# Stage 3 attention pipeline: longer lag before the weights-times-values product and a deeper ring of split weight tiles

A Trainium2 kernel in raw Bass, reviewed for correctness before it was run.

## The reference

~~~python
import jax, jax.numpy as jnp
from jax import lax
import numpy as np
D_MODEL = 1024
BATCH = 1
SEQ = 2048
DEPTH = 1
POOL_WIDTH = D_MODEL // 2
POOL_WINDOWS = (2, 4, 8, 16)
N_POOL_GROUPS = len(POOL_WINDOWS)
POOL_GROUP = POOL_WIDTH // N_POOL_GROUPS
N_HEADS = 8
HEAD_DIM = 64
ATTN_WIDTH = N_HEADS * HEAD_DIM
Q_BLOCK = 128
IN_WIDTH = 2 * POOL_WIDTH + 4 * ATTN_WIDTH + 2 * D_MODEL
RMS_EPS = 1e-6
kernel_name = "hybrid_pool_stickbreak_gated"
def rms_norm(x, g):
    xf = x.astype(jnp.float32)
    y = xf * lax.rsqrt(jnp.mean(xf * xf, axis=-1, keepdims=True) + RMS_EPS)
    return (y * g.astype(jnp.float32)).astype(x.dtype)
def multiscale_pool(u, w_group, scale):
    B, S, _ = u.shape
    grp = u.astype(jnp.float32).reshape(B, S, N_POOL_GROUPS, POOL_GROUP)
    cs = jnp.cumsum(grp, axis=1)
    pos = jnp.arange(S)
    means = []
    for g, w in enumerate(POOL_WINDOWS):
        c = cs[:, :, g]
        prev = jnp.pad(c, ((0, 0), (w, 0), (0, 0)))[:, :S]
        cnt = jnp.minimum(pos + 1, w).astype(jnp.float32)[None, :, None]
        means.append((c - prev) / cnt)
    pooled = jnp.stack(means, axis=2) - grp
    mixed = jnp.einsum('bsgc,gcd->bsgd', pooled, w_group.astype(jnp.float32))
    return (mixed.reshape(B, S, POOL_WIDTH) * scale.astype(jnp.float32)).astype(u.dtype)
def stick_breaking_attention(q, k, v):
    B, S, H, Dh = q.shape
    n_blocks = S // Q_BLOCK
    qb = q.reshape(B, n_blocks, Q_BLOCK, H, Dh).transpose(1, 0, 2, 3, 4)
    kf = k.astype(jnp.float32)
    vf = v.astype(jnp.float32)
    key_pos = jnp.arange(S)
    inv_sqrt_d = 1.0 / float(np.sqrt(Dh))
    def one_block(args):
        q_blk, blk = args
        logits = jnp.einsum('bqhd,bkhd->bhqk', q_blk.astype(jnp.float32), kf) * inv_sqrt_d
        q_pos = blk * Q_BLOCK + jnp.arange(Q_BLOCK)
        mask = (key_pos[None, :] < q_pos[:, None])[None, None]
        log_beta = jax.nn.log_sigmoid(logits)
        log_1m_beta = jnp.where(mask, jax.nn.log_sigmoid(-logits), 0.0)
        later = lax.cumsum(log_1m_beta, axis=3, reverse=True) - log_1m_beta
        wts = jnp.where(mask, jnp.exp(log_beta + later), 0.0)
        return jnp.einsum('bhqk,bkhd->bqhd', wts, vf)
    out = lax.map(one_block, (qb, jnp.arange(n_blocks)))
    return out.transpose(1, 0, 2, 3, 4).reshape(B, S, H, Dh).astype(q.dtype)
def setup_inputs(seed: int = 0) -> dict:
    key = jax.random.key(seed)
    ks = jax.random.split(key, 11)
    f32 = jnp.float32
    x = jax.random.normal(ks[0], (BATCH, SEQ, D_MODEL), f32)
    norm_g = 1.0 + 0.05 * jax.random.normal(ks[1], (DEPTH, D_MODEL), f32)
    w_in = jax.random.normal(ks[2], (DEPTH, D_MODEL, IN_WIDTH), f32) * D_MODEL ** -0.5
    b_gate = 0.01 * jax.random.normal(ks[3], (DEPTH, 2 * D_MODEL), f32)
    pool_w = jax.random.normal(ks[4], (DEPTH, N_POOL_GROUPS, POOL_GROUP, POOL_GROUP), f32) * POOL_GROUP ** -0.5
    pool_scale = 1.0 + 0.1 * jax.random.normal(ks[5], (DEPTH, POOL_WIDTH), f32)
    w_pool_up = jax.random.normal(ks[6], (DEPTH, POOL_WIDTH, D_MODEL), f32) * POOL_WIDTH ** -0.5
    w_attn_up = jax.random.normal(ks[7], (DEPTH, ATTN_WIDTH, D_MODEL), f32) * ATTN_WIDTH ** -0.5
    w_out = jax.random.normal(ks[8], (DEPTH, D_MODEL, D_MODEL), f32) * D_MODEL ** -0.5
    final_g = 1.0 + 0.05 * jax.random.normal(ks[9], (D_MODEL,), f32)
    return {"x": x, "norm_g": norm_g, "w_in": w_in, "b_gate": b_gate, "pool_w": pool_w,
            "pool_scale": pool_scale, "w_pool_up": w_pool_up, "w_attn_up": w_attn_up,
            "w_out": w_out, "final_g": final_g}
def reference(x, norm_g, w_in, b_gate, pool_w, pool_scale, w_pool_up, w_attn_up, w_out, final_g):
    B, S, D = x.shape
    splits = np.cumsum([POOL_WIDTH, POOL_WIDTH, ATTN_WIDTH, ATTN_WIDTH, ATTN_WIDTH, ATTN_WIDTH]).tolist()
    for l in range(DEPTH):
        h = rms_norm(x, norm_g[l])
        proj = jnp.einsum('bsd,de->bse', h, w_in[l])
        u_pool, z_pool, q, k, v, z_attn, gate_logits = jnp.split(proj, splits, axis=-1)
        y_pool = multiscale_pool(u_pool, pool_w[l], pool_scale[l]) * jax.nn.silu(z_pool)
        attn = stick_breaking_attention(q.reshape(B, S, N_HEADS, HEAD_DIM),
                                        k.reshape(B, S, N_HEADS, HEAD_DIM),
                                        v.reshape(B, S, N_HEADS, HEAD_DIM))
        y_attn = attn.reshape(B, S, ATTN_WIDTH) * jax.nn.silu(z_attn)
        gates = jax.nn.sigmoid(gate_logits + b_gate[l]).reshape(B, S, 2, D)
        merged = (gates[:, :, 0] * jnp.einsum('bsp,pd->bsd', y_pool, w_pool_up[l])
                  + gates[:, :, 1] * jnp.einsum('bsa,ad->bsd', y_attn, w_attn_up[l]))
        x = x + jnp.einsum('bsd,de->bse', merged, w_out[l])
    return rms_norm(x, final_g)
_drawn_inputs = setup_inputs
def setup_inputs(seed=0):
    import zlib
    import numpy as np
    out = dict(_drawn_inputs(seed))
    spreads = {}
    factors = {'b_gate': 45.241}
    for name, (base, spread) in spreads.items():
        noise = np.random.default_rng([zlib.crc32(name.encode()), seed]).standard_normal(out[name].shape)
        drawn = base * np.exp(spread * noise) if base else spread * noise
        out[name] = __import__('jax').numpy.asarray(drawn.astype(out[name].dtype))
    for name, factor in factors.items():
        out[name] = (out[name] * factor).astype(out[name].dtype)
    return out
~~~

## The kernel before

This version passed the check below.

Parts that the change does not touch are left out, as marked.

~~~python
from contextlib import ExitStack
import concourse.bass as bass
from concourse import mybir
F32 = mybir.dt.float32
F32R = mybir.dt.float32r
ALU = mybir.AluOpType
ACT = mybir.ActivationFunctionType
P = 128
SEQ = 2048
D = 1024
KT = D // P
TT = SEQ // P
CH = 512
NC = SEQ // CH
HD = 64
HEADS = 8
PAIRS = HEADS // 2
AW = HEADS * HD
WINDOWS = (2, 4, 8, 16)
PAD = max(WINDOWS)
EPS = 1e-6
SCALE = HD ** -0.5
MASK = -1.0e30
DMA = 16
POOL_ORDER = (3, 2, 1, 0)
S_U, S_ZP, S_Q, S_K, S_ZA, S_G = 0, 4, 8, 12, 20, 24
# ... lines 27 to 54 left out
K_RAW, V_RAW, KM, Q_RAW = (4 * n for n in (2 * CH, 2 * 4 * HD, SEQ, 2 * 2 * P))
Y_BYTES, Z_BYTES = 4 * AW // P * CH, 4 * 2 * CH
# ... lines 57 to 86 left out
class Opening:
    SLOTS, EARLY = 4, 3
# ... lines 89 to 113 left out
def build(nc, x, x_T, norm_gT, w_strips, w_v, b_gateT, pool_w, pool_scaleT, w_pool_up, w_attn_up, w_out,
          final_g, pool_fix, out):
    def scratch(name, shape):
        return nc.dram_tensor(name, shape, F32, kind="Internal").ap()
# ... lines 118 to 124 left out
    with ExitStack() as ctx:
        def sem(name):
            return ctx.enter_context(nc.semaphore(name))
        psum = ctx.enter_context(nc.psum_tensor("psum", [P, 8, 512], F32))
# ... lines 129 to 166 left out
def stage1(nc, sem, psum, sb, ident, ident_r, mask_f, mask_r, gcol, bcol, pscol, hT_hi, hT_lo, w_raw, w_hi,
# ... lines 168 to 176 left out
    WV = KT // 2
# ... lines 178 to 191 left out
    with nc.Block() as block:
# ... lines 193 to 226 left out
        def _(pool):
# ... lines 228 to 237 left out
            for t in range(TT):
                for hb in range(2):
# ... lines 240 to 242 left out
                    pool.tensor_tensor(hT_lo[:, k, t * P:(t + 1) * P],
                                       scaled[:, hb, :].rearrange("p (k n) -> p k n", k=4),
                                       hT_hi[:, k, t * P:(t + 1) * P].bitcast(F32),
                                       ALU.subtract).then_inc(lo_done, 1)
                if t == TT // 2:
                    pool.wait_ge(strip_hi, 1)
                    pool.tensor_tensor(w_lo[:, 0, :, :], w_raw[:, :, :], w_hi[:, 0, :, :].bitcast(F32),
                                       ALU.subtract).then_inc(strip_lo, 1)
        @block.scalar
        def _(act):
# ... lines 253 to 291 left out
        def _(dve):
# ... lines 293 to 332 left out
            def weights_lo(i):
                part = slice(2 * i, 2 * i + 2)
                dve.wait_ge(wv_hi_done, i + 1)
                dve.tensor_tensor(wv_lo[:, part, :], wv_raw[:, part, :], wv_hi[:, part, :].bitcast(F32),
                                  ALU.subtract).then_inc(wv_lo_done, 1)
            dve.wait_ge(const_in, DMA)
            mean(0)
# ... lines 340 to 392 left out
def stage2(nc, sem, psum, sb, pscol, hT_hi, hT_lo, w_raw, w_hi, w_lo, w_strips, pool_w, pool_fix,
           qk_d, mix_d, store, stored_before, stored, head_loads):
    G = len(WINDOWS)
    W = PAD + SEQ
# ... lines 397 to 406 left out
    UM, QM = G, 2 * PAIRS
# ... lines 408 to 423 left out
    with nc.Block() as block:
# ... lines 425 to 527 left out
        def _(pool):
            def weights_lo(n, slot):
                pool.wait_ge(hi_done, n + 1)
                pool.tensor_tensor(w_lo[:, slot, :, :], w_raw[:, :, :], w_hi[:, slot, :, :].bitcast(F32),
                                   ALU.subtract).then_inc(lo_done, 1)
            for t in (*us, *sums):
                pool.memset(t[:, 0:PAD], 0.0).then_inc(zeroed, 1)
            pool.sem_inc(lo_done, 1)
            pool.wait_ge(pw_hi_done, 1)
            pool.tensor_tensor(pw_lo[:, :, :], pw[:, :, :], pw_hi[:, :, :].bitcast(F32),
                               ALU.subtract).then_inc(pw_lo_done, 1)
            weights_lo(1, 1)
            for n in range(2, 4):
# ... lines 541 to 546 left out
        def _(dve):
            dve.wait_ge(zeroed, 4)
            dve.wait_ge(pw_in, 2 * DMA)
            for j in range(UM):
# ... lines 551 to 569 left out
                dve.scalar_tensor_tensor(pooled[:, :], src[:, PAD:W], 1.0 / WINDOWS[g], u[:, PAD:W],
                                         ALU.mult, ALU.subtract).then_inc(level, 1)
                dve.wait_ge(level, n + 2)
                if j >= 1:
# ... lines 574 to 576 left out
                dve.tensor_tensor(pl_lo[:, :], pooled[:, :], pl_hi[:, :].bitcast(F32),
                                  ALU.subtract).then_inc(pool_lo, 1)
        @block.tensor
        def _(pe):
            def strip(n, slot, free, behind_first=None):
                pe.wait_ge(lo_done, n + 1)
                for c in range(NC):
                    if isinstance(n, int) and n == 0 and c == 0:
                        pe.sem_inc(proj_done, 1)
                        continue
                    free(c)
                    strip_product(pe, psum[:, c % 2, :], w_hi[:, slot, :, :], w_lo[:, slot, :, :], hT_hi, hT_lo,
                                  slice(c * CH, (c + 1) * CH)).then_inc(proj_done, 1)
                    if c == 0 and behind_first:
                        behind_first()
            def mix(j, chunks=range(NC)):
                pe.wait_ge(pool_lo, j + 1)
                for c in chunks:
                    tok = slice(c * CH, (c + 1) * CH)
                    use = use_of_mix(j, c)
                    if 4 * j + c >= 2:
                        back = use - 2 if c >= 2 else use_of_mix(j - 1, c + 2)
                        pe.wait_ge(staged, back + 1)
                    g = order[j]
                    last = split3(pe, psum[:, 2 + c % 2, :], pw_hi[:, g, :], pw_lo[:, g, :],
                                  pl_hi[:, tok], pl_lo[:, tok], True, True)
                    last.then_inc(mixed, 1)
            def free_u(j):
                def wait(c):
                    if 4 * j + c >= 2:
                        pe.wait_ge(copied, 4 * j + c - 1)
                return wait
            def free_strip(j):
                def wait(c):
                    if isinstance(j, int) and j == 0 and c < 2:
                        pe.wait_ge(copied, 4 * UM - 1 + c)
                    elif isinstance(j, int) and j == 1 and c < 2:
                        pe.wait_ge(staged, use_of_strip(0, c + 2) + 1)
                    elif c < 2:
                        pe.wait_ge(staged, j * 4 + (4 * G + c - 1))
                    else:
                        pe.wait_ge(staged, use_of_strip(j, c - 2) + 1)
                return wait
            for j in range(UM):
                if j == 1:
                    pe.wait_ge(pw_lo_done, 1)
                strip(j, j % 2, free_u(j))
                if j >= 1:
                    mix(j - 1)
            strip(UM, 0, free_strip(0))
            mix(UM - 1, (0, 1))
            strip(UM + 1, 1, free_strip(1), lambda: mix(UM - 1, (2, 3)))
            with pe.Fori(1, QM // 2) as p:
                for r in range(2):
                    strip(p * 2 + (UM + r), r, free_strip(p * 2 + r))
            pe.wait_ge(lo_done, UM + QM + 1)
            pe.wait_ge(staged, use_of_strip(QM - 1, 2) + 1)
            strip_product(pe, psum[:, 0, :], w_hi[:, 0, :, :], w_lo[:, 0, :, :], hT_hi, hT_lo, slice(0, CH))
def attention_items():
    return [(e, i, c, (i % 4 + 1) * P if c == i // 4 else CH, c == i // 4, c == 0)
            for e in range(2) for i in reversed(range(TT)) for c in reversed(range(i // 4 + 1))]
def stage3(nc, sem, psum, sb, ident, ident_r, mask_r, bcol, hT_hi, hT_lo, w_raw, w_hi, w_lo, w_strips,
           mix_d, yp_d, za_d, at_d, gate_d, res, stored_before, res_stored, y_stored, opening,
           head_loads):
    ITEMS = attention_items()
    NI = len(ITEMS)
    T_LAG, AV_LAG = 2, 3
    LOAD = 4
    STRIPS = 6
    GROUPS = STRIPS * NC
    MM = 3 * KT
    ROWS = 2 * TT
    AHEAD = MM + MM // 2
    ROW_OF = {}
    for n, it in enumerate(ITEMS):
        if it[5]:
            ROW_OF[n] = len(ROW_OF)
    row_at = [sum(1 for m in ROW_OF if m < n) for n in range(NI)]
    cost = [450.0 + 3.1 * it[3] for it in ITEMS]
    due = [round(sum(cost[:s + 1]) / sum(cost) * GROUPS * MM) for s in range(NI)]
    fin = [next(s for s in range(NI) if due[s] >= (k + 1) * MM) for k in range(GROUPS)]
    due_first = [max(due[s], min(2 * MM, AHEAD + 4 * (s + 1)), min(3 * MM, 2 * MM + 4 * (s - 1)))
                 for s in range(NI)]
    fin_first = [-1, 2] + fin[2:]
    LATE, KEPT = fin[GROUPS - NC - 1], (GROUPS - NC) * MM
    due_last = [due[s] if s <= LATE else KEPT + round((due[s] - KEPT) * (NC - 1) / NC) for s in range(NI)]
    fin_last = [next(s for s in range(NI) if due_last[s] >= (k + 1) * MM) for k in range(GROUPS - 1)] + [NI + AV_LAG]
    def first_item(test):
        return next(n for n, it in enumerate(ITEMS) if test(it))
    def last_item(test):
        return max(n for n, it in enumerate(ITEMS) if test(it))
    kv_units = [(e, c, last_item(lambda it: it[0] == 1 - e and it[2] == c) - (NI if e == 0 else 0))
                for e in range(2) for c in reversed(range(NC))]
    k_step = [before + 1 for _e, _c, before in kv_units]
    v_step = [before + AV_LAG + 1 for _e, _c, before in kv_units]
    QN = 4
    q_units = [(e, r) for e in range(2) for r in reversed(range(TT // 2))]
    def q_last(u):
        e, r = q_units[u % len(q_units)]
        return last_item(lambda it: it[0] == e and it[1] // 2 == r) - (0 if u >= 0 else NI)
    q_before = [q_last(u - QN) for u in range(len(q_units))]
    q_step = [max(q_before[u] + 1, first_item(lambda it: it[0] == e and it[1] // 2 == r) - 4)
              for u, (e, r) in enumerate(q_units)]
    w_step = [fin[(NC * (j - 2) + NC - 1) % GROUPS] + 1 - (NI if j < 2 else 0) for j in range(STRIPS)]
    first_steps = {("k", 0): -9, ("q", 0): -8, ("v", 0): -7, ("k", 1): -6, ("v", 1): -5, ("k", 2): 0, ("k", 3): 1,
                   ("v", 2): 1, ("v", 3): 3, ("w", 1): 5}
    BIAS_STEP = 6
    k_raw, v_raw, q_raw = head_loads.k_raw, head_loads.v_raw, head_loads.q_raw
    sb.at += K_RAW + V_RAW
    km = sb("km", [P, SEQ], F32R)
    sb.at += Q_RAW
    vm = sb("vm", [P, TT, 2 * HD], F32R)
    qm_hi = sb("qm_hi", [P, QN, 2 * P], F32R)
    qm_lo = sb("qm_lo", [P, QN, 2 * P], F32R)
    keep = sb("keep", [P, 2, CH + 1])
    beta = sb("beta", [P, 4, CH])
    left = sb("left", [P, 2, CH + 1])
    wt = sb("wt", [P, 2, 4, 2, P], F32R)
    half_sum = sb("half_sum", [P, 2 * P])
    row_sum = sb("row_sum", [P, 2 * P])
    mix_t = sb("mix_t", [P, CH])
    bias = sb("bias", [P, 4])
    y_out = sb("y_out", [P, 2, CH])
    w_in, w_hi_done, w_lo_done = head_loads.w_in, sem("s3_w_hi"), sem("s3_w_lo")
    k_in, v_in, q_in = head_loads.k_in, head_loads.v_in, head_loads.q_in
    k_hi, v_hi, q_hi = sem("s3_k_hi"), sem("s3_v_hi"), sem("s3_q_hi")
    k_lo, v_lo, q_lo = sem("s3_k_lo"), sem("s3_v_lo"), sem("s3_q_lo")
    scored, turned, weighed = sem("s3_scored"), sem("s3_turned"), sem("s3_weighed")
    keep_done, beta_done = sem("s3_keep"), sem("s3_beta")
    scanned, weights = sem("s3_scanned"), sem("s3_weights")
    wt_hi_done, wt_lo_done = sem("s3_wt_hi"), sem("s3_wt_lo")
    half_done, row_done, y_done = sem("s3_half"), sem("s3_row"), sem("s3_y")
    proj_done, act_out, silu_done, yp_done = sem("s3_proj"), sem("s3_act_out"), sem("s3_silu"), sem("s3_yp")
    mix_in = sem("s3_mix_in")
    ones, sp_tick, bias_done = sem("s3_ones"), sem("s3_sp_tick"), sem("s3_bias")
    NK, NQ = len(kv_units), len(q_units)
    def event(pair, per, n):
        p, o = pair
        return p * per + (o * per + n + 1)
    def wait(eng, s, value, unit=1):
        if not isinstance(value, int) or value > 0:
            eng.wait_ge(s, value * unit)
    def turns(eng, walk):
        walk(0, range(-NI, 0), False, False, True)
        walk(0, range(NI), False, True, True)
        with eng.Fori(1, PAIRS - 1) as p:
            walk(p, range(NI), True, True, True)
        walk(PAIRS - 1, range(NI), True, True, False)
        walk(PAIRS, range(10), True, False, False)
    def placed(p, s, prev, own, nxt):
        def here(step):
            if s < 0:
                return (p, 0) if step == s else None
            for there, offset in ((own, 0), (prev, -1), (nxt, 1)):
                if there and step == s - offset * NI:
                    return (p, offset)
            return None
        return here
    def operand(here, p, s, prev, own, kind, u, step):
        if (s < 0 or (own and not prev)) and (kind, u) in first_steps:
            if s == first_steps[kind, u]:
                return (p, 0)
            if s < 0 or step >= 0:
                return None
        return here(step)
    def formed(p, s, prev, own, nxt, k, lag, first=fin):
        if own and s == (fin_last if not nxt else fin if prev else first)[k] + lag:
            return (p, 0)
        if prev and s + NI == (fin if own else fin_last)[k] + lag:
            return (p, -1)
        return None
    def bank_s(n):
        return psum[:, 2 + n % 2, :]
    def bank_t(n):
        return psum[:, 4 + n % 2, :]
    def bank_o(row):
        return psum[:, 6 + row % 2, 0:2 * P]
    def last_stores(sp):
        sp.dma_start(gate_d[4 * PAIRS - 1, :, SEQ - CH:SEQ], res[:, 1, :]).then_inc(res_stored[1], DMA)
        sp.dma_start(at_d[PAIRS - 1, HD:P, 0:CH], y_out[HD:P, 1, :]).then_inc(y_stored[1], DMA)
    before_in_all = 4 * (len(WINDOWS) + 2 * PAIRS) // 2 * DMA
    with nc.Block() as block:
        @block.sync
        def _(sp):
# ... lines 761 to 824 left out
            def walk(p, steps, prev, own, nxt):
                for s in steps:
# ... lines 827 to 850 left out
                    for n in ROW_OF:
                        if ITEMS[n][1] % 4 == 0:
                            if (pair := here(n + AV_LAG + 2)) and (own or n < NI - 1):
                                store_y(pair, n)
            sp.sem_inc(w_in, DMA)
            turns(sp, walk)
        @block.tensor
        def _(pe):
            def projections(p, have):
                for j in range(STRIPS):
                    pe.wait_ge(w_lo_done, event((p, 0), STRIPS, j))
                    for c in range(NC):
                        k = j * NC + c
                        if k < have:
                            continue
                        if 2 <= k < 2 * NC + 2:
                            pe.wait_ge(silu_done, event((p, 0), 2 * NC, k - 2))
                        else:
                            wait(pe, act_out, event((p, 0), GROUPS, k - 2))
                        tok = slice(c * CH, (c + 1) * CH)
                        for kt in range(KT):
                            hi, lo = w_hi[:, j % 2, kt, :], w_lo[:, j % 2, kt, :]
                            o = psum[:, k % 2, :]
                            pe.matmul(o, hi, hT_hi[:, kt, tok], start=kt == 0, stop=False)
                            yield
                            pe.matmul(o, hi, hT_lo[:, kt, tok], start=False, stop=False)
                            yield
                            last = pe.matmul(o, lo, hT_hi[:, kt, tok], start=False, stop=kt == KT - 1)
                            if kt == KT - 1:
                                last.then_inc(proj_done, 1)
                            yield
            def score(pair, n):
                e, i, c, w, first, _l = ITEMS[n]
                wait(pe, beta_done, event(pair, NI, n - 2))
                pe.wait_ge(k_lo, event(pair, NK, NC * e + NC - 1 - c))
                u = TT // 2 * (e + 1) - 1 - i // 2
                pe.wait_ge(q_lo, event(pair, NQ, u))
                cols = slice(i % 2 * P, i % 2 * P + P)
                o = bank_s(n)
                keys = slice(c * CH, c * CH + w)
                pe.matmul(o[:, 0:w], qm_hi[:, u % QN, cols], km[:, keys], start=True, stop=False)
                last = pe.matmul(o[:, 0:w], qm_lo[:, u % QN, cols], km[:, keys], start=False, stop=not first)
                if first:
                    last = pe.matmul(o[:, w - P:w], ident_r[:, :], mask_r[:, :], start=False, stop=True)
                last.then_inc(scored, 1)
            def turn(pair, n):
                w = ITEMS[n][3]
                pe.wait_ge(weights, event(pair, NI, n))
                wait(pe, wt_lo_done, event(pair, NI, n - 2))
                for j in range(w // P):
                    a = CH - w + j * P
                    last = pe.transpose(bank_t(n)[:, j * P:(j + 1) * P], beta[:, n % 4, a:a + P], ident[:, :])
                last.then_inc(turned, 1)
            def weigh(pair, n):
                e, i, c, w, first, final = ITEMS[n]
                row = row_at[n]
                pe.wait_ge(wt_lo_done, event(pair, NI, n))
                pe.wait_ge(v_lo, event(pair, NK, NC * e + NC - 1 - c))
                if first:
                    wait(pe, row_done, event(pair, ROWS, row - 2))
                for j in range(w // P):
                    last = pe.matmul(bank_o(row), vm[:, NC * c + j, :],
                                     wt[:, n % 2, j, :, :].rearrange("p a q -> p (a q)"),
                                     start=first and j == 0, stop=final and j == w // P - 1)
                last.then_inc(weighed, 1)
            def walk(p, steps, prev, own, nxt):
                have = 1 if own and not prev else 0
                if own:
                    proj = running[0] = projections(p, have)
                    plan = due_first if have else due if nxt else due_last
                else:
                    proj, plan = running[0], [round((s + 1) / (AV_LAG + 1) * MM) for s in range(AV_LAG + 1)]
                done = have * MM
                if have:
                    pe.sem_inc(proj_done, 1)
                    for done in range(MM + 1, AHEAD + 1):
                        next(proj)
                for s in steps:
                    here = placed(p, s, prev, own, nxt)
                    forming = own or (prev and s <= AV_LAG)
                    half = (plan[s - 1] if s > 0 else 0) + plan[s] if forming else 0
                    for n in range(NI):
                        if pair := here(n):
                            score(pair, n)
                    while forming and 2 * done < half:
                        next(proj)
                        done += 1
                    for n in range(NI):
                        if pair := here(n + T_LAG):
                            turn(pair, n)
                    while forming and done < plan[s]:
                        next(proj)
                        done += 1
                    for n in range(NI):
                        if pair := here(n + AV_LAG):
                            weigh(pair, n)
            running = [None]
            turns(pe, walk)
        @block.scalar
        def _(act):
            def split_k(pair, u):
                _e, c, before = kv_units[u]
                act.wait_ge(k_in[u % 2], event(pair, NK // 2, u // 2) * (2 * DMA))
                wait(act, scored, event(pair, NI, before))
                act.activation(km[:, c * CH:(c + 1) * CH], k_raw[:, u % 2, :], ACT.Copy).then_inc(k_hi, 1)
            def split_v(pair, u):
                _e, c, before = kv_units[u]
                act.wait_ge(v_in[u % 2], event(pair, NK // 2, u // 2) * DMA)
                wait(act, weighed, event(pair, NI, before))
                act.activation(vm[:, 4 * c:4 * c + 4, 0:HD], v_raw[:, u % 2, :, :], ACT.Copy).then_inc(v_hi, 1)
            def split_q(pair, u):
                act.wait_ge(q_in[u % 2], event(pair, NQ // 2, u // 2) * (2 * DMA))
                wait(act, scored, event(pair, NI, q_before[u]))
                act.activation(qm_hi[:, u % QN, :], q_raw[:, u % 2, :], ACT.Copy).then_inc(q_hi, 1)
            def split_w(pair, j):
                act.wait_ge(w_in, event(pair, STRIPS, j) * DMA)
                wait(act, proj_done, event(pair, GROUPS, NC * (j - 2) + NC - 1))
                act.activation(w_hi[:, j % 2, :, :], w_raw[:, :, :], ACT.Copy).then_inc(w_hi_done, 1)
            def sigmoids(pair, n):
                w = ITEMS[n][3]
                act.wait_ge(scored, event(pair, NI, n))
                wait(act, scanned, event(pair, NI, n - 2))
                act.activation(keep[:, n % 2, CH - w:CH], bank_s(n)[:, 0:w], ACT.Sigmoid,
                               scale=-SCALE).then_inc(keep_done, 1)
                wait(act, turned, event(pair, NI, n - 4))
                act.activation(beta[:, n % 4, CH - w:CH], bank_s(n)[:, 0:w], ACT.Sigmoid,
                               scale=SCALE).then_inc(beta_done, 1)
            def high_part(pair, n):
                w = ITEMS[n][3]
                act.wait_ge(turned, event(pair, NI, n))
                wait(act, weighed, event(pair, NI, n - 2))
                act.activation(wt[:, n % 2, 0:w // P, 0, :], bank_t(n)[:, 0:w].rearrange("p (j q) -> p j q", q=P),
                               ACT.Copy).then_inc(wt_hi_done, 1)
            def other_half(pair, n):
                e, row = ITEMS[n][0], ROW_OF[n]
                mine, other = slice(e * HD, e * HD + HD), slice(HD - e * HD, 2 * HD - e * HD)
                act.wait_ge(weighed, event(pair, NI, n))
                wait(act, row_done, event(pair, ROWS, row - 1))
                act.activation(half_sum[mine, :], bank_o(row)[other, :], ACT.Copy).then_inc(half_done, 1)
            def result(pair, k):
                act.wait_ge(proj_done, event(pair, GROUPS, k))
                if k < 2 and isinstance(pair[0], int) and sum(pair) == 0:
                    act.wait_ge(stored_before[k % 2], before_in_all)
                wait(act, res_stored[k % 2], event(pair, GROUPS // 2, k // 2 - 1), DMA)
                if k < 2 * NC:
                    act.activation(res[:, k % 2, :], psum[:, k % 2, :], ACT.Sigmoid).then_inc(act_out, 1)
                else:
                    b = k // NC - 2
                    act.wait_ge(bias_done, event(pair, 1, 0))
                    act.activation(res[:, k % 2, :], psum[:, k % 2, :], ACT.Sigmoid,
                                   bias=bias[:, b:b + 1]).then_inc(act_out, 1)
            def fetch_bias(pair):
                wait(act, act_out, event(pair, GROUPS, -1))
                act.sem_inc(bias_tick, 1)
                act.activation(bias[:, :], bcol[:, bass.ds(pair[0] * 4 + pair[1] * 4, 4)],
                               ACT.Copy).then_inc(bias_done, 1)
            def walk(p, steps, prev, own, nxt):
                for s in steps:
                    here = placed(p, s, prev, own, nxt)
                    for n in range(NI):
                        if pair := here(n):
                            sigmoids(pair, n)
                    for u in range(NK):
                        if pair := operand(here, p, s, prev, own, "k", u, k_step[u]):
                            split_k(pair, u)
                        if pair := operand(here, p, s, prev, own, "v", u, v_step[u]):
                            split_v(pair, u)
                    for u in range(NQ):
                        if pair := operand(here, p, s, prev, own, "q", u, q_step[u]):
                            split_q(pair, u)
                    for j in range(STRIPS):
                        if pair := operand(here, p, s, prev, own, "w", j, w_step[j]):
                            if not (s < 0 and j == 0):
                                split_w(pair, j)
                    if pair := here(BIAS_STEP):
                        fetch_bias(pair)
                    for n in range(NI):
                        if pair := here(n + T_LAG):
                            high_part(pair, n)
                    for n in ROW_OF:
                        if pair := here(n + AV_LAG + 1):
                            other_half(pair, n)
                    for k in range(GROUPS):
                        if pair := formed(p, s, prev, own, nxt, k, 1, fin_first):
                            result(pair, k)
            bias_tick = sem("s3_bias_tick")
            act.sem_inc(w_hi_done, 1)
            turns(act, walk)
        @block.vector
        def _(dve):
            def scan(pair, n):
                w, first = ITEMS[n][3:5]
                span = slice(CH - w, CH + 1)
                if first:
                    carry = 1.0
                else:
                    dve.wait_ge(scanned, event(pair, NI, n - 1))
                    a = CH - ITEMS[n - 1][3]
                    carry = left[:, (n - 1) % 2, a:a + 1]
                dve.wait_ge(keep_done, event(pair, NI, n))
                k = keep[:, n % 2, span][:, ::-1]
                dve.tensor_tensor_scan(left[:, n % 2, span][:, ::-1], k, k, carry,
                                       ALU.mult, ALU.bypass).then_inc(scanned, 1)
            def weight(pair, n):
                w = ITEMS[n][3]
                dve.wait_ge(beta_done, event(pair, NI, n))
                dve.wait_ge(scanned, event(pair, NI, n))
                dve.tensor_tensor(beta[:, n % 4, CH - w:CH], beta[:, n % 4, CH - w:CH],
                                  left[:, n % 2, CH - w + 1:CH + 1], ALU.mult).then_inc(weights, 1)
            def low_part(pair, n):
                w = ITEMS[n][3]
                dve.wait_ge(wt_hi_done, event(pair, NI, n))
                dve.tensor_tensor(wt[:, n % 2, 0:w // P, 1, :],
                                  bank_t(n)[:, 0:w].rearrange("p (j q) -> p j q", q=P),
                                  wt[:, n % 2, 0:w // P, 0, :].bitcast(F32), ALU.subtract).then_inc(wt_lo_done, 1)
            def add_halves(pair, n):
                e, row = ITEMS[n][0], ROW_OF[n]
                mine = slice(e * HD, e * HD + HD)
                dve.wait_ge(half_done, event(pair, ROWS, row))
                wait(dve, y_done, event(pair, ROWS, row - 1))
                dve.tensor_tensor(row_sum[mine, :], bank_o(row)[mine, :], half_sum[mine, :],
                                  ALU.add).then_inc(row_done, 1)
            def silu(pair, k):
                dve.wait_ge(act_out, event(pair, GROUPS, k))
                dve.tensor_tensor(res[:, k % 2, :], psum[:, k % 2, :], res[:, k % 2, :],
                                  ALU.mult).then_inc(silu_done, 1)
            def walk(p, steps, prev, own, nxt):
                for s in steps:
                    here = placed(p, s, prev, own, nxt)
                    for n in range(NI):
                        if pair := here(n + T_LAG + 1):
                            low_part(pair, n)
                    for n in range(NI):
                        if pair := here(n):
                            scan(pair, n)
                    for n in range(NI):
                        if pair := here(n):
                            weight(pair, n)
                    for n in ROW_OF:
                        if pair := here(n + AV_LAG + 1):
                            add_halves(pair, n)
                    for k in range(2 * NC):
                        if pair := formed(p, s, prev, own, nxt, k, 1, fin_first):
                            silu(pair, k)
            dve.wait_ge(ones, 2)
            turns(dve, walk)
        @block.gpsimd
        def _(pool):
            before = []
            def step(out_, a, b, op, s, value):
                if before:
                    pool.wait_ge(*before)
                pool.tensor_tensor(out_, a, b, op).then_inc(s, 1)
                before[:] = [s, value]
            def low_k(pair, u):
                c = kv_units[u][1]
                pool.wait_ge(k_hi, event(pair, NK, u))
                low = km[HD:P, c * CH:(c + 1) * CH]
                step(low, k_raw[HD:P, u % 2, :], low.bitcast(F32), ALU.subtract, k_lo, event(pair, NK, u))
            def low_v(pair, u):
                c = kv_units[u][1]
                pool.wait_ge(v_hi, event(pair, NK, u))
                step(vm[:, 4 * c:4 * c + 4, HD:2 * HD], v_raw[:, u % 2, :, :],
                     vm[:, 4 * c:4 * c + 4, 0:HD].bitcast(F32), ALU.subtract, v_lo, event(pair, NK, u))
            def low_q(pair, u):
                pool.wait_ge(q_hi, event(pair, NQ, u))
                step(qm_lo[:, u % QN, :], q_raw[:, u % 2, :], qm_hi[:, u % QN, :].bitcast(F32),
                     ALU.subtract, q_lo, event(pair, NQ, u))
            def low_w(pair, j):
                pool.wait_ge(w_hi_done, event(pair, STRIPS, j))
                step(w_lo[:, j % 2, :, :], w_raw[:, :, :], w_hi[:, j % 2, :, :].bitcast(F32),
                     ALU.subtract, w_lo_done, event(pair, STRIPS, j))
            def finish_row(pair, n):
                e, i, row = ITEMS[n][0], ITEMS[n][1], ROW_OF[n]
                mine = slice(e * HD, e * HD + HD)
                u = row // 4
                pool.wait_ge(row_done, event(pair, ROWS, row))
                if i % 4 == 3:
                    wait(pool, y_stored[u % 2], event(pair, 4, u // 2 - 1), DMA)
                step(y_out[mine, u % 2, i % 4 * P:i % 4 * P + P], row_sum[mine, 0:P],
                     row_sum[mine, P:2 * P], ALU.add, y_done, event(pair, ROWS, row))
# ... lines 1132 to 1135 left out
            def walk(p, steps, prev, own, nxt):
                before.clear()
                for s in steps:
# ... lines 1139 to 1147 left out
                    for n in ROW_OF:
                        if pair := here(n + AV_LAG + 1):
                            finish_row(pair, n)
                    for c in range(NC):
# ... lines 1152 to 1165 left out
def stage4(nc, sem, psum, sb, sb_y, sb_end, x, gate_d, final_g, out, res_stored, y_stored, opening,
           ident_r, last_stores):
    UK = AW // P
# ... lines 1169 to 1179 left out
    UP, SLOTS, EARLY = 2 * KT, opening.SLOTS, opening.EARLY
# ... lines 1181 to 1199 left out
    NM, NT = KT, CH // P
# ... lines 1201 to 1214 left out
    with nc.Block() as block:
# ... lines 1216 to 1383 left out
        def _(dve):
# ... lines 1385 to 1387 left out
            def weights_lo(a, b):
                for i in range(a, b):
                    dve.wait_ge(raw_hi, i + 1)
                    hi, lo, slot = piece(i)
                    dve.tensor_tensor(lo, slot, hi.bitcast(F32), ALU.subtract).then_inc(raw_lo, 1)
            def y0_low(c):
                for k in range(UK):
                    dve.wait_ge(y_hi_done[0], event(c, UK, k))
                    dve.tensor_tensor(y_lo[0][:, k, :], y_lo[0][:, k, :].bitcast(F32),
                                      y_hi[0][:, k, :].bitcast(F32), ALU.subtract).then_inc(y_lo_done[0], 1)
            def y1_low(c, *tiles):
                for k in tiles:
                    dve.wait_ge(y_hi_done[1], event(c, UK, k))
                    dve.tensor_tensor(y_lo[1][:, k, :], z_raw[:, k % 2, :], y_hi[1][:, k, :].bitcast(F32),
                                      ALU.subtract).then_inc(y_lo_done[1], 1)
            def apply_gates(c, m):
                for b in range(2):
# ... lines 1405 to 1460 left out
        def _(pool):
# ... lines 1462 to 1468 left out
            def merge(c, m):
# ... lines 1470 to 1473 left out
                pool.tensor_tensor(m_lo[:, m, :], gate[:, g, :], m_hi[:, m, :].bitcast(F32),
                                   ALU.subtract).then_inc(m_lo_done, 1)
            with pool.Fori(0, NC) as c:
                for k in range(UK):
# ... lines 1478 to 1480 left out
def kernel(x, norm_g, w_in, b_gate, pool_w, pool_scale, w_pool_up, w_attn_up, w_out, final_g):
# ... lines 1482 to 1509 left out
    args = {n: nc.dram_tensor("in_" + n, a.shape, mybir.dt.from_np(a.dtype), kind="ExternalInput").ap()
            for n, a in arrays.items()}
    out = nc.dram_tensor("out_0", (SEQ, D), F32, kind="ExternalOutput").ap()
# ... lines 1513 to 1516 left out
~~~

## The change

The change gives the attention pipeline more slack between splitting the transposed weights into high and low parts and multiplying them with the values. The product moves from three steps behind its score to four (`AV_LAG`), so the tensor engine should rarely wait on the vector engine's low part. One more item is then in flight, so the split weight buffer `wt` grows from two slots to three (`WT`). Its index and the wait that frees a slot both change from 2 to `WT`.

~~~diff
--- before.py
+++ after.py
@@ -639,9 +639,9 @@
            mix_d, yp_d, za_d, at_d, gate_d, res, stored_before, res_stored, y_stored, opening,
            head_loads):
     ITEMS = attention_items()
     NI = len(ITEMS)
-    T_LAG, AV_LAG = 2, 3
+    T_LAG, AV_LAG, WT = 2, 4, 3
     LOAD = 4
     STRIPS = 6
     GROUPS = STRIPS * NC
     MM = 3 * KT
@@ -690,9 +690,9 @@
     qm_lo = sb("qm_lo", [P, QN, 2 * P], F32R)
     keep = sb("keep", [P, 2, CH + 1])
     beta = sb("beta", [P, 4, CH])
     left = sb("left", [P, 2, CH + 1])
-    wt = sb("wt", [P, 2, 4, 2, P], F32R)
+    wt = sb("wt", [P, WT, 4, 2, P], F32R)
     half_sum = sb("half_sum", [P, 2 * P])
     row_sum = sb("row_sum", [P, 2 * P])
     mix_t = sb("mix_t", [P, CH])
     bias = sb("bias", [P, 4])
@@ -909,9 +909,9 @@
                 if first:
                     wait(pe, row_done, event(pair, ROWS, row - 2))
                 for j in range(w // P):
                     last = pe.matmul(bank_o(row), vm[:, NC * c + j, :],
-                                     wt[:, n % 2, j, :, :].rearrange("p a q -> p (a q)"),
+                                     wt[:, n % WT, j, :, :].rearrange("p a q -> p (a q)"),
                                      start=first and j == 0, stop=final and j == w // P - 1)
                 last.then_inc(weighed, 1)
             def walk(p, steps, prev, own, nxt):
                 have = 1 if own and not prev else 0
@@ -977,10 +977,10 @@
                                scale=SCALE).then_inc(beta_done, 1)
             def high_part(pair, n):
                 w = ITEMS[n][3]
                 act.wait_ge(turned, event(pair, NI, n))
-                wait(act, weighed, event(pair, NI, n - 2))
-                act.activation(wt[:, n % 2, 0:w // P, 0, :], bank_t(n)[:, 0:w].rearrange("p (j q) -> p j q", q=P),
+                wait(act, weighed, event(pair, NI, n - WT))
+                act.activation(wt[:, n % WT, 0:w // P, 0, :], bank_t(n)[:, 0:w].rearrange("p (j q) -> p j q", q=P),
                                ACT.Copy).then_inc(wt_hi_done, 1)
             def other_half(pair, n):
                 e, row = ITEMS[n][0], ROW_OF[n]
                 mine, other = slice(e * HD, e * HD + HD), slice(HD - e * HD, 2 * HD - e * HD)
@@ -1059,11 +1059,11 @@
                                   left[:, n % 2, CH - w + 1:CH + 1], ALU.mult).then_inc(weights, 1)
             def low_part(pair, n):
                 w = ITEMS[n][3]
                 dve.wait_ge(wt_hi_done, event(pair, NI, n))
-                dve.tensor_tensor(wt[:, n % 2, 0:w // P, 1, :],
+                dve.tensor_tensor(wt[:, n % WT, 0:w // P, 1, :],
                                   bank_t(n)[:, 0:w].rearrange("p (j q) -> p j q", q=P),
-                                  wt[:, n % 2, 0:w // P, 0, :].bitcast(F32), ALU.subtract).then_inc(wt_lo_done, 1)
+                                  wt[:, n % WT, 0:w // P, 0, :].bitcast(F32), ALU.subtract).then_inc(wt_lo_done, 1)
             def add_halves(pair, n):
                 e, row = ITEMS[n][0], ROW_OF[n]
                 mine = slice(e * HD, e * HD + HD)
                 dve.wait_ge(half_done, event(pair, ROWS, row))
~~~

## The check

The check is the build for the chip, then a run in the instruction-level simulator with its race detector on. The run must end, and the outputs must be finite and agree with the reference within bounds. The ways it can end:

A. it passes
B. a data race: two accesses to the same memory (SBUF, PSUM or DRAM) that nothing orders, a PSUM bank conflict among them
C. a semaphore race: a wait that different increments can meet, or an increment or clear that is not ordered with a wait and can change what the wait sees
D. deadlock or hang: instructions wait on each other for ever, whether the build finds the cycle, the simulator stops, or the run times out
E. NaN or inf turns up in an output or on the way
F. wrong values: finite, but they differ from the reference by more than the check allows
G. a read of memory that was never written or still holds another tile's data, or an access out of bounds
H. the build refuses the kernel: no space, an operand or instruction that the hardware rules do not allow, or a check of the builder such as low-precision accumulation
I. the chip stops the program with an error

## The review, before the run

**Step order.** Item n is scored at step n, and `turn` and `high_part` run at n+2. `low_part` runs at n+3, `weigh` now at n+4, and `other_half`, `add_halves` and `finish_row` at n+5. Within one PE step the order is `score`, some projections, `turn`, more projections, `weigh`.

**`wt` inside one pair.** ACT writes half 0, DVE writes half 1 and PE reads both.
- `high_part(n)` waits for `weighed` of n-3, which PE issues at step n+1, before the `turn(n)` of step n+2.
- `low_part(n)` follows through `wt_hi_done`.
- With slot n % 3, the previous user is n-3, so the order is complete here.

**`wt` across pairs.** This place deserves the least trust. The slot is `n % WT`, where n restarts at 0 for each pair. The wait `event(pair, NI, n - WT)` counts items continuously across pairs. The two agree only if NI is a multiple of WT.
- `attention_items` gives 4·(1+2+3+4) = 40 items per head and NI = 80. 80 % 3 = 2. The old ring of two divided 80, as do the `% 2` and `% 4` rings that remain.
- The last items of a pair are 77 in slot 2, 78 in slot 0 and 79 in slot 1.
- Item 0 of the next pair takes slot 0, last used by item 78. Its wait is for 80p − 2 increments, which covers only item 77.
- Item 1 takes slot 1, last used by item 79. Its wait covers only item 78.
- Item 2 takes slot 2, last used by item 77, and waits for item 79, so it is safe.

The other wait does not close the gap. `high_part(0)` also waits for `turned`, and PE issues `turn(0)` in step 82, counted from the old pair. `weigh(78)` is issued in that same step, after `turn` and after another batch of projections. `turned` can therefore fire before `weigh(78)` has been issued. ACT may then overwrite slot 0 while PE still has to read it. Step 83 repeats this with `turn(1)` and `weigh(79)` on slot 1.

The bytes overlap. Item 78 (i = 1) has w = 256 and reads blocks 0–1; item 79 reads block 0. The new items are 512 wide and write blocks 0–3. `low_part` inherits the missing order, since it waits only on `wt_hi_done`. The first occurrence is between pair 0 and pair 1. The damaged rows would be i = 1 and i = 0 of the second head, so the values would probably be wrong as well.

**`bank_t`.** `turn(n)` waits for `wt_lo_done` of n-2, which follows the ACT read. The ring is 2 and 80 is even. Safe.

**`bank_o`, `half_sum`, `row_sum`.** The `row_done`, `half_done` and `y_done` waits are unchanged, and producers and consumers shift together. For one-item rows, `weigh(n)` at n+4 needs `add_halves(n-2)` at n+3. Safe.

**`vm`.** `v_step` follows AV_LAG: −23, −10, −1, 4, 17, 30, 39, 44. No entry changes sign, so `operand` still picks the right pair. `split_v` waits for `weighed` one step behind PE. First-turn values arrive by step 3, and chunk 0 is first used at step 7. Safe.

**Tail.** The PE plan has five entries, 5, 10, 14, 19 and 24, which complete MM. `result` of the last group falls at tail step 5, inside `range(10)`. No work is lost.

**Deadlock.** `weigh` needs `low_part` from the preceding DVE step, which is looser than before. No cycle found.

**Space.** `wt` grows by 4 KiB per partition, and `half_sum` through `y_out` move up. The allocator's limit and stage 4's overlays are in omitted lines, so a refusal or a new overlap is possible but not shown.

**Numerics and shapes.** The arithmetic and access patterns are otherwise unchanged.

Chances: A 5%, B 84%, C 1%, D 1%, E 0.5%, F 4%, G 1%, H 3%, I 0.5%.

Forecast: B.

## The result

The version failed with a data race.

~~~text
RaceCondition: Single-core race (core 0)
WRITE(wt_2871) without proper synchronization with prior op READ(wt_2871) which is PE instruction #2967, but this WRITE is only synchronized with PE instructions through #2962.
Prior Instruction I-5978 :  PE Matmult wait:S[s3_row]>=R[PE_tmp_5975] out=[dt.float32@psum_set+3072:[[4096, 128], [1, 256]]] in=[dt.float32r@wt_2871_set:[[3072, 128], [1, 256]], dt.float32r@vm_2865_set:[[2048, 128], [1, 128]]] start_tensor_calc=True stop_tensor_calc=False tile_size=(128, 128) tile_position=(0, 0) 
Current Instruction I-11096 : ACT Activation wait:S[s3_weighed]>=R[Activation_tmp_11075] out=[dt.float32r@wt_2871_set:[[3072, 128], [256, 4], [1, 128]]] in=[dt.float32@psum_set+2048:[[4096, 128], [1, 512]], 0, 1, 0] func=ActivationFunctionType.Copy  update:S[s3_wt_hi]++1
~~~

## Why

**The fault.** The slot and the wait that frees it count items in two different ways. The slot is `wt[:, n % WT, ...]`, where n restarts at 0 for each pair of heads. The wait is `wait(act, weighed, event(pair, NI, n - WT))`, and `event` counts on across pairs. For the first items of a pair they name the same earlier item only if NI is a multiple of WT. `attention_items` gives 40 items per head, so NI = 80, and 80 % 3 = 2.

At the end of a pair, items 77, 78 and 79 use slots 2, 0 and 1. Item 0 of pair p takes slot 0, which item 78 used last. Its wait is for 80p − 2 increments of `weighed`, and those are complete once item 77 has been weighed.

**The message, counted out.**
- The read has no offset in `wt`, so it is slot 0. It has no offset in `vm`, so c = 0 and j = 0.
- Its output at 3072 is bank 6, an even row. `start_tensor_calc=True stop_tensor_calc=False` means a first item with more than one block in a one-chunk row. Only items 36 and 78 fit slot 0 as well.
- The write fills four blocks of slot 0 from offset 2048, which is bank 4. So its item has w = 512 and an even number.
- After item 36, slot 0 goes to item 39, which is one block wide. After item 78 it goes to item 0 of the next pair, which fits.

**The gap from #2962 to #2967.** `high_part` also waits for `turned`. In step 82 of the old pair, which is step 2 of the new one, PE runs `turn` for item 0, then projections, then `weigh` for item 78. With `due[1]` = 16 and `due[2]` = 24, the first projection loop stops at 20. Four more products follow the turn before `weigh`.

If #2962 is the last transpose of that turn, those four are #2963 to #2966 and the first product of item 78 is #2967. This fits exactly, provided the numbering leaves separate waits out, which nothing printed shows.

**Both changes are needed.** With `AV_LAG` at 3, `weigh` for item 78 would be issued in step 81, ahead of that turn, and the `turned` wait would cover it. The move to 4 puts it behind the turn, and the ring of 3 makes the `weighed` wait one item short. The changed lines in `weigh` and `low_part` only follow the new index. `low_part` inherits the missing order through `wt_hi_done`.

**Repair.** None is shown. A small one keeps three slots and waits for the slot's true last user at a pair's start: `event(pair, NI, n - (2 if n < 2 else WT))` in `high_part`. Item 0 then waits for item 78 and item 1 for item 79. Item 2 already waits for item 79, which is later than its slot's last user, item 77. In the first pair the value is not positive and `wait` skips it.

No cycle appears. `weigh` for item 78 needs `low_part` from step 81 and `row_done` for item 76, and the ACT work that both depend on comes ahead of that `high_part`. This adds the missing order and does not merely quiet the checker. Not run.

Setting `WT` to 4 would also make the counts agree, since 80 % 4 = 0. It costs 4 KiB more per partition, and whether that fits is not shown. Not run.

**Not settled.** The register waits place both instructions inside the pair loop, but the message does not give the trip. The report names one conflict. Item 1 against item 79 in slot 1 follows from the same arithmetic but is not reported.

## On a chip

Harm is likely if ACT is already waiting there: it may overwrite slot 0 as soon as `turned` fires, while PE still has four projection products to run before it reads item 78's weights, so rows i = 1 and i = 0 of the second head could come out wrong and finite with no error. This rests on the code's order and on the Trainium skill's architecture overview, which says the engines run in parallel and synchronize only through semaphores; no chip run is shown.

## The review in hindsight

The review was right in letter and cause. The deciding step was "The two agree only if NI is a multiple of WT", followed by counting NI as 80 and listing the slots of items 77 to 79 and 0 to 2 across the pair boundary.

It then tested whether another wait closed the gap by accident. It found that `turn(0)` and `weigh(78)` fall in the same PE step with the turn first. That step mattered, because with the old lag the `turned` wait would have hidden the short `weighed` wait.

The conflict it named, item 78's product in slot 0 against item 0's high part, is the one that the message's offsets and flags single out. It spoke of "another batch of projections" without counting them; four products, from `due`, also fit the instruction numbers in the message if separate waits are not numbered. No real flaw.

## What to carry to other kernels

When a ring's depth changes, check that it divides the number of items per outer trip if the slot index restarts each trip while the semaphore count runs on. If it does not divide, write down the last user of each slot at the boundary and compare it with the item the wait covers. When a pipeline lag changes too, look again at the waits that ordered things only in passing, because a consumer moved behind a signal in its engine's program is no longer covered by that signal.
